# A change to a kernel

A Trainium2 kernel in raw Bass. Each change is traced through the code before it is run; then its result is given, and at the end why.

## The inputs

From the reference program:

~~~python
D_MODEL = 1024
BATCH = 1
SEQ = 2048
DEPTH = 1
N_MIXERS = 2
N_LRU = (DEPTH + N_MIXERS - 1) // N_MIXERS
N_SSD = DEPTH // N_MIXERS
CONV_W = 4
EPS = 1e-6
LRU_WIDTH = D_MODEL
LRU_HEADS = 8
LRU_BLOCK = LRU_WIDTH // LRU_HEADS
LRU_C = 8.0
SSD_D_INNER = 2 * D_MODEL
SSD_HEAD_DIM = 64
SSD_HEADS = SSD_D_INNER // SSD_HEAD_DIM
SSD_GROUPS = 4
SSD_HPG = SSD_HEADS // SSD_GROUPS
SSD_STATE = 128
SSD_CHUNK = 128
SSD_CONV_DIM = SSD_D_INNER + 2 * SSD_GROUPS * SSD_STATE
SSD_IN_DIM = SSD_D_INNER + SSD_CONV_DIM + SSD_HEADS
N_EXPERTS = 16
N_EXPERT_GROUPS = 4
EXPERTS_PER_GROUP = N_EXPERTS // N_EXPERT_GROUPS
TOP_K = 2
D_EXPERT = D_MODEL // 4
kernel_name = "hybrid_rglru_ssd_grouped_moe_adaln"
~~~

The reference program's inputs, by name, type and shape:

~~~text
x: float32 [1, 2048, 1024]
c: float32 [1, 1024]
ada_w: float32 [1, 1024, 6144]
ada_b: float32 [1, 6144]
norm1_g: float32 [1, 1024]
norm2_g: float32 [1, 1024]
lru_w_in: float32 [1, 1024, 2048]
lru_conv_w: float32 [1, 4, 1024]
lru_conv_b: float32 [1, 1024]
lru_wa: float32 [1, 8, 128, 128]
lru_ba: float32 [1, 1024]
lru_wx: float32 [1, 8, 128, 128]
lru_bx: float32 [1, 1024]
lru_lambda: float32 [1, 1024]
lru_w_out: float32 [1, 1024, 1024]
ssd_w_in: float32 [0, 1024, 5152]
ssd_conv_w: float32 [0, 4, 3072]
ssd_conv_b: float32 [0, 3072]
ssd_dt_bias: float32 [0, 32]
ssd_a_log: float32 [0, 32]
ssd_d: float32 [0, 32]
ssd_norm_g: float32 [0, 2048]
ssd_w_out: float32 [0, 2048, 1024]
router_w: float32 [1024, 16]
router_b: float32 [16]
moe_w_gate: float32 [1, 16, 1024, 256]
moe_w_up: float32 [1, 16, 1024, 256]
moe_w_down: float32 [1, 16, 256, 1024]
final_norm_g: float32 [1024]
~~~

## The kernel

This version passes the check below. Parts that the changes do not touch are left out, as marked.

~~~python
import concourse.bass as bass
from concourse import mybir
from contextlib import ExitStack
F32 = mybir.dt.float32
F32R = mybir.dt.float32r
I32 = mybir.dt.int32
ALU = mybir.AluOpType
ACT = mybir.ActivationFunctionType
AX = mybir.AxisListType
ds = bass.ds
P = 128
D = 1024
S = 2048
KD = D // P
NT = S // P
NB = 512
EPS = 1e-6
LRU_C = 8.0
CONV = 4
VROWS = 4 + CONV + 3
HALF = S // 2
E = 16
# ... lines 23 to 25 left out
TOPK = 2
MAXB = S * TOPK // P + E
LEAD = 3
WE = KD * 2 * FE + FE // P * D
SLOTS = E * S
LESS = 3
SKIP = 1 << 17
RING = 8
def at_least(it, k):
    return not isinstance(it, int) or it >= k
# ... lines 36 to 49 left out
def norm_and_lru(nc, sem, cst, io, cond, y_dram, mod_dram, slots):
    ctx = ExitStack()
    with ctx:
        at32 = lambda: -(-nc.sbuf_base // 32) * 32
        def sb(n, s, d=F32):
            at[n] = at32()
            return ctx.enter_context(nc.sbuf_tensor(n, s, d))
        at = {}
        over = lambda n, s, base, skip=0: nc.alloc_sbuf_tensor_at(n, s, F32, offset=at[base] + 4 * skip)
# ... lines 59 to 65 stand in the diff
        gw = sb("gate_w", [P, 2, P])
        gwh, gwl = sb("gate_w_hi", [P, 2, P], F32R), sb("gate_w_lo", [P, 2, P], F32R)
        vec, dec = sb("v_cols", [P, VROWS, KD]), sb("decay", [P, 2, KD])
# ... lines 69 to 74 stand in the diff
        zero = sb("zero3", [P, CONV - 1])
        XB, TR, TI, A, T, M, GE = [sb(n, [P, HALF]) for n in ("XB", "TR", "TI", "A", "T", "M", "GE")]
        XBh, XBl = sb("XBh", [P, NB], F32R), sb("XBl", [P, NB], F32R)
        carry = sb("carry", [P, 1])
# ... lines 79 to 86 stand in the diff
        px = [ps("px0", [P, NB]), ps("px1", [P, NB])]
        pg = [ps("pg0", [P, NB]), ps("pg1", [P, NB])]
# ... lines 89 to 94 stand in the diff
        x_in = [sem(f"x_in{u}") for u in range(len(XT))]
# ... lines 96 to 102 stand in the diff
        gw_in = sem("gw_in")
        s_a, s_b = sem("sp_a"), sem("sp_b")
        gw_hi_done, gw_lo_done, xbh_done, xbl_done = [sem(n) for n in ("gw_hi_done", "gw_lo_done", "xbh_done", "xbl_done")]
        x_mm, g_mm, gate_mm = sem("x_mm"), sem("g_mm"), sem("gate_mm")
        xu_ready, halo_ready, tap0, tap1, tap2, conv = [sem(n) for n in
                                                       ("xu_ready", "halo_ready", "tap0", "tap1", "tap2", "conv")]
        tr_ready, ti_ready, a_ready, sq_ready, m_ready = [sem(n) for n in
                                                          ("tr_ready", "ti_ready", "a_ready", "sq_ready", "m_ready")]
        root_ready, ix_ready, b_ready, scan_ready, carried, gelu, y_ready, y_out = [sem(n) for n in
                          ("root_ready", "ix_ready", "b_ready", "scan_ready", "carried", "gelu", "y_ready", "y_out")]
# ... lines 113 to 119 left out
        NH = HALF // NB
# ... lines 121 to 128 left out
        def _(sp):
            def load_gate(j):
                sp.nop(nofuse=True)
                sp.dma_start(raw["g"][:], w_v[:, :, ds(j * P, P)]).then_inc(raw_in["g"], 16)
            def load_gw(j):
                sp.nop(nofuse=True)
                sp.dma_start(gw[:, 0], io["lru_wa"][0, ds(j, 1)].rearrange("o i q -> (o i) q")).then_inc(gw_in, 16)
                sp.dma_start(gw[:, 1], io["lru_wx"][0, ds(j, 1)].rearrange("o i q -> (o i) q")).then_inc(gw_in, 16)
            def store_y(j, h):
                sp.wait_ge(y_ready, 2 * j + h + 1)
                sp.nop(nofuse=True)
                sp.dma_start(y_v[:, ds(j, 1), h * TH:(h + 1) * TH, :].rearrange("p o t n -> p (o t) n"),
                             M[:].rearrange("p (t n) -> p t n", n=P)).then_inc(y_out, 16)
            def fill_pads(j):
                sp.nop(nofuse=True)
                for i in range(E // KD):
                    for t in slots:
                        sp.dma_start(t[ds(j * (E // KD * S) + i * S, P), :], io["x"][0, 0:P, :]).then_inc(pad_filled, 16)
            def body(j, last):
                if not last:
                    sp.wait_ge(lo_done["x"], j + 1)
                    sp.dma_start(raw["x"][:], w_v[:, :, ds(j * P + (D + P), P)]).then_inc(raw_in["x"], 16)
# ... lines 151 to 154 left out
                if at_least(j, 1):
# ... lines 156 to 160 left out
            assert KD == 4 * D // NB
            def load_bias(m):
                sp.nop(nofuse=True)
                sp.dma_start(mrow[:], io["ada_b"][0:1, ds(m * NB + 2 * D, NB)]).then_inc(bias_in, 16)
            def store_mod(m):
                sp.wait_ge(mrow_ready, m + 1)
                sp.nop(nofuse=True)
                sp.dma_start(mod_dram[0:1, ds(m * NB, NB)], mrow[:]).then_inc(mo, 16)
                sp.wait_ge(mo, m * 16 + 16)
            def load_tile(it):
                if it >= XR:
# ... lines 172 to 178 stand in the diff
                     (io["norm1_g"][0], KD)]
            r0 = 0
# ... lines 181 to 193 stand in the diff
            store_mod(KD - 1)
            sp.wait_ge(y_out, 16 * 2 * KD)
            sp.wait_ge(pad_filled, 16 * 2 * E)
        @block.scalar
        def _(act):
            ada_v = io["ada_w"][0].rearrange("(p k) n -> p k n", k=KD)
            for q in range(KD // 2):
                act.dma_start(ada[:, 2 * q:2 * q + 2], ada_v[:, 2 * q:2 * q + 2, 0:2 * D]).then_inc(ada_in[q], 16)
# ... lines 202 to 208 stand in the diff
                act.wait_ge(ssq_ready, it)
                nc.scalar.activation(junk[:], xt[it % XR][:], ACT.Square, accum_out=ssq[:, it:it + 1]).then_inc(ssq_ready, 1)
# ... lines 211 to 265 stand in the diff
                nc.scalar.activation(TR[:, n * NB:(n + 1) * NB], pr[:], ACT.Tanh, scale=0.5,
                                     bias=gb[:, 0, ds(j, 1)]).then_inc(tr_ready, 1)
                act.nop(nofuse=True)
                nc.scalar.activation(TI[:, n * NB:(n + 1) * NB], pi[:], ACT.Tanh, scale=0.5,
                                     bias=gb[:, 1, ds(j, 1)]).then_inc(ti_ready, 1)
            def decay(hh, j, first):
                act.wait_ge(tr_ready, (hh + 1) * NH)
                if not first:
                    act.wait_ge(scan_ready, hh)
                act.nop(nofuse=True)
                nc.scalar.activation(T[:], TR[:], ACT.Tanh, scale=dec[:, 0, ds(j, 1)], bias=dec[:, 0, ds(j, 1)])
                act.nop(nofuse=True)
                nc.scalar.activation(A[:], TR[:], ACT.Exp, scale=dec[:, 1, ds(j, 1)], bias=dec[:, 1, ds(j, 1)])\
                    .then_inc(a_ready, 1)
                act.wait_ge(a_ready, hh + 1)
# ... lines 281 to 292 stand in the diff
            def branch(j, hh, n, begins, ends):
                c = hh * NH + n
# ... lines 295 to 301 stand in the diff
                    act.wait_ge(ix_ready, hh)
                act.nop(nofuse=True)
                nc.scalar.activation(XB[:, n * NB:(n + 1) * NB], xu[:, n, 0:NB], ACT.Identity,
                                     scale=cw[:, 0, ds(j, 1)], bias=cb[:, ds(j, 1)]).then_inc(tap0, 1)
            def halo(c, n, ends_channel):
                if not (isinstance(c, int) and c == 0):
                    act.wait_ge(conv, c)
                tail = zero[:] if ends_channel else xu[:, n, NB:]
                nc.scalar.activation(xu[:, 1 - n, 0:CONV - 1], tail, ACT.Copy).then_inc(halo_ready, 1)
            def high_xb(c, n):
# ... lines 312 to 314 left out
                nc.scalar.activation(XBh[:], XB[:, n * NB:(n + 1) * NB], ACT.Copy).then_inc(xbh_done, 1)
            def body(j, last):
                begins = not at_least(j, 1)
                for h in range(2):
                    hh = 2 * j + h
                    c = hh * NH
                    before = not (begins and h == 0)
                    jp = j if h == 1 else j - 1
                    if h == 0 and not begins:
                        act.wait_ge(g_mm, 4 * j)
                        convert("g", j)
                    if before:
                        gates_out(c - 1, 1, jp)
                    if h == 0 and not begins:
                        act.wait_ge(gw_in, 32 * (j + 1))
                        act.wait_ge(gate_mm, 4 * j)
# ... lines 331 to 344 stand in the diff
                    branch(j, hh, 1, begins, last)
# ... lines 346 to 354 stand in the diff
                        act.wait_ge(s_b, 13)
                    if before:
# ... lines 357 to 369 stand in the diff
        def _(dve):
            nc.vector.memset(zero[:], 0.0).then_inc(cond_ready, 1)
            dve.wait_ge(cth_ready, 1)
# ... lines 373 to 376 left out
            def weigh(k):
                if k % 2 == 0:
                    dve.wait_ge(ada_in[k // 2], 16)
                dve.wait_ge(acc_step, k)
                if k == 0:
                    nc.vector.tensor_scalar(acc[:], ada[:, 0], cond[:, 0:1], None, ALU.mult).then_inc(acc_step, 1)
                else:
                    nc.vector.scalar_tensor_tensor(acc[:], ada[:, k], cond[:, k:k + 1], acc[:], ALU.mult, ALU.add)\
                        .then_inc(acc_step, 1)
            def diagonal(it):
                dve.wait_ge(std_ready, it + 1)
                nc.vector.reciprocal(rstd[:, it:it + 1], std[:, it:it + 1]).then_inc(diag_ready, 1)
                dve.wait_ge(diag_ready, 2 * it + 1)
                if it >= NDIAG:
                    dve.wait_ge(turned, it - NDIAG + 1)
                if it < FIRST_SCALED:
                    nc.vector.tensor_scalar(diag[:, it % NDIAG], cst["ident"][:], rstd[:, it:it + 1], None, ALU.mult)\
                        .then_inc(diag_ready, 1)
                else:
                    nc.vector.tensor_scalar(xt[it % XR][:], xt[it % XR][:], rstd[:, it:it + 1], None, ALU.mult)\
                        .then_inc(diag_ready, 1)
            def columns():
                dve.wait_ge(rows_and_sums, 2)
                nc.vector.tensor_tensor(vec[:, 8:10], pg[1][:, 0:2 * KD].rearrange("p (a k) -> p a k", k=KD), vec[:, 8:10],
                                        ALU.add).then_inc(vec_ready, 1)
# ... lines 402 to 420 stand in the diff
            def low_gates(j):
                dve.wait_ge(gw_hi_done, j + 1)
                nc.vector.tensor_tensor(gwl[:], gw[:], gwh[:].bitcast(F32), ALU.subtract).then_inc(gw_lo_done, 1)
            weigh(0)
# ... lines 425 to 460 stand in the diff
            nc.vector.tensor_tensor(sp_t[:, 4], sp_t[:, 4], sp_t[:, 5], ALU.add).then_inc(s_b, 1)
            dve.wait_ge(s_b, 5)
            nc.vector.tensor_tensor(sp_t[:, 3], sp_t[:, 3], sp_t[:, 1], ALU.mult).then_inc(s_b, 1)
            nc.vector.reciprocal(sp_t[:, 5], sp_t[:, 4]).then_inc(s_b, 1)
# ... lines 465 to 476 stand in the diff
                nc.vector.tensor_tensor(M[:], M[:], GE[:], ALU.mult).then_inc(y_ready, 1)
            def mod_row(m):
                dve.wait_ge(msum, m + 1)
# ... lines 480 to 492 left out
            def scan(hh, starts, first):
                dve.wait_ge(b_ready, hh + 1)
                if not first:
# ... lines 496 to 500 left out
            def taps(j, c, n):
                xb = XB[:, n * NB:(n + 1) * NB]
                dve.wait_ge(tap0, c + 1)
                for w, before, done in ((1, None, tap1), (2, tap1, tap2), (3, tap2, conv)):
                    if before is not None:
                        dve.wait_ge(before, c + 1)
                    nc.vector.scalar_tensor_tensor(xb, xu[:, n, w:w + NB], cw[:, w, ds(j, 1)], xb,
                                                   ALU.mult, ALU.add).then_inc(done, 1)
            def low_xb(c, n):
# ... lines 510 to 512 left out
                nc.vector.tensor_tensor(XBl[:], XB[:, n * NB:(n + 1) * NB], XBh[:].bitcast(F32), ALU.subtract).then_inc(xbl_done, 1)
            def body(j, last):
                begins = not at_least(j, 1)
                for h in range(2):
                    hh = 2 * j + h
                    c = hh * NH
                    before = not (begins and h == 0)
                    if h == 0 and not begins:
                        low_weights("g", j)
                    if before:
                        gated_input(hh - 1)
                    if h == 0 and not begins:
                        low_gates(j)
                    if before:
                        root_arg(hh - 1)
# ... lines 528 to 551 stand in the diff
            scan_input(2 * KD - 1)
            scan(2 * KD - 1, False, False)
            finish(2 * KD)
        @block.gpsimd
        def _(pool):
            ada_v = io["ada_w"][0].rearrange("(p k) n -> p k n", k=KD)
            KH = KD // 4
            NM = 4 * D // NB
            def load(m, q):
# ... lines 561 to 570 stand in the diff
                    if k % KH == 0:
                        pool.wait_ge(stg_in[q % 2], m * 32 + 16 * (q // 2 + 1))
                    if k == 0:
                        if at_least(m, 1):
                            pool.wait_ge(msum, m)
                        pool.nop(nofuse=True)
                        nc.gpsimd.tensor_scalar(macc[:], stg[:, q % 2, k % KH], cond[:, k:k + 1], 0.0, ALU.mult, ALU.add).then_inc(ma, 1)
                        continue
                    pool.wait_ge(ma, m * KD + k)
                    pool.nop(nofuse=True)
                    nc.gpsimd.tensor_scalar(mtmp[:], stg[:, q % 2, k % KH], cond[:, k:k + 1], 0.0, ALU.mult, ALU.add).then_inc(mt, 1)
                    pool.wait_ge(mt, m * (KD - 1) + k)
                    nc.gpsimd.tensor_tensor(macc[:], macc[:], mtmp[:], ALU.add).then_inc(ma, 1)
                    if k % KH == KH - 1:
# ... lines 585 to 587 left out
                        elif not last:
# ... lines 589 to 593 left out
        @block.tensor
        def _(pe):
# ... lines 596 to 602 stand in the diff
                        last = nc.tensor.matmul(dst, rows, diag[:, it % NDIAG], start=True, stop=True)
                    else:
                        last = nc.tensor.transpose(dst, rows, cst["ident"][:])
# ... lines 606 to 624 stand in the diff
                return last
            def body(j, last):
                def gates(h, n):
                    c = (2 * j + h) * NH + n
                    if h == 0 and n == 0:
                        pe.wait_ge(gw_lo_done, j + 1)
                    pe.wait_ge(xbl_done, c + 1)
# ... lines 632 to 638 stand in the diff
                        last_mm = nc.tensor.matmul(dst[:], gwl[:, g], XBh[:], start=False, stop=True)
                    last_mm.then_inc(gate_mm, 1)
                def mod_sum():
                    pe.wait_ge(ma, KD * j + KD)
                    if at_least(j, 1):
                        pe.wait_ge(mrow_ready, j)
                    nc.tensor.matmul(pmod[:], cst["ones"][:], macc[:], start=True, stop=True).then_inc(msum, 1)
                for h in range(2):
# ... lines 647 to 671 stand in the diff
DOWN = KD * 2 * FE
NQ = 4
# ... lines 674 to 677 left out
def load_quarter(sp, io, w, raws, i, q):
    raw, arrived = raws[q][:], w["in"][q]
    src = lambda t: io[t][0, expert_at(i)].rearrange("(k p) f -> p k f", p=P)
    if q == NQ - 1:
        sp.dma_start(raw.rearrange("p (k n) -> p k n", n=D), src("moe_w_down")).then_inc(arrived, 16)
    else:
        ks = slice(QAT[q] // (2 * FE), QAT[q + 1] // (2 * FE))
        dst = raw.rearrange("p (k a f) -> p k a f", a=2, f=FE)
        sp.dma_start(dst[:, :, 0], src("moe_w_gate")[:, ks]).then_inc(arrived, 16)
        sp.dma_start(dst[:, :, 1], src("moe_w_up")[:, ks]).then_inc(arrived, 16)
def out_and_route(nc, ctx, sem, cst, io, dr, tab, w, g2row):
    if True:
        sb = lambda n, s, d=F32: ctx.enter_context(nc.sbuf_tensor(n, s, d))
        ps = lambda n, s: ctx.enter_context(nc.psum_tensor(n, s, F32))
# ... lines 692 to 696 left out
        w["over"] = lambda name, shape, slot, d=F32, skip=0: nc.alloc_sbuf_tensor_at(name, shape, d, offset=at + 4 * (slot * D + skip))
# ... lines 698 to 700 left out
        ssq, var, root0, part, rstd = [sb(n, [P, 2]) for n in ("b_ssq", "b_var", "b_root0", "b_part", "b_rstd")]
# ... lines 702 to 707 left out
        GT = 2
# ... lines 709 to 713 left out
        posf, later = sb("posf", [P, TOPK, GT]), sb("later", [P, TOPK, GT])
# ... lines 715 to 723 left out
        first, sole, second, flag = [sb(n, [P, MAXB]) for n in ("d_first", "d_sole", "d_second", "d_flag")]
# ... lines 725 to 727 left out
        pt = ps("b_pt", [P, D])
# ... lines 729 to 732 left out
        w.update(nhalf=nhalf, consts=consts, CONSTS=CONSTS)
# ... lines 734 to 740 left out
        w.update(sent=sent, sent_x=sent_x, tabled=tabled)
        yhi, ylo, mm, gated, resid = sem("b_yhi"), sem("b_ylo"), sem("b_mm"), sem("b_gated"), sem("b_resid")
        sqd, root_step, rooted, scaled, shifted = sem("b_sq"), sem("b_root_step"), sem("b_rooted"), sem("b_scaled"), sem("b_shifted")
        turned, hT_ready, routed, logit = sem("b_turned"), sem("b_hT_s"), sem("b_routed"), sem("b_logit")
# ... lines 745 to 790 left out
        def out_scalar(act):
            def high(it):
                u = it % 2
                act.wait_ge(y_in[u], it // 2 * 16 + 16)
                if it >= 2:
                    act.wait_ge(mm, it - 1)
                nc.scalar.activation(yh[u][:], yt[:, u], ACT.Copy).then_inc(yhi, 1)
            def squares(it):
                act.wait_ge(resid, it + 1)
                if it >= 2:
                    act.wait_ge(rooted, it - 1)
                nc.scalar.activation(gy[:], x2[:, it % RING], ACT.Square, scale=1.0 / 32,
                                     accum_out=ssq[:, it % 2:it % 2 + 1]).then_inc(sqd, 1)
            def evacuate(it):
                act.wait_ge(turned, it + 1)
                if it >= 1:
                    act.wait_ge(routed, it)
                else:
                    act.wait_ge(cols_ready, 5)
                nc.scalar.activation(hT[:], pt[:], ACT.Copy).then_inc(hT_ready, 1)
# ... lines 811 to 813 left out
            def high_w(q):
                act.wait_ge(w["in"][q], 16 * QLOADS[q])
                dst = w["hi"][:, QAT[q]:QAT[q + 1]] if q < NQ - 1 else w["dn"][:, 0:WE - DOWN]
                nc.scalar.activation(dst, w["raw"][q][:], ACT.Copy).then_inc(w["hi_done"], 1)
            high(0)
            for k in range(KD):
                act.wait_ge(wr_in[k // 2], 32)
                nc.scalar.activation(wo_hi[:, k], wr[:, k], ACT.Copy).then_inc(wo_h, 1)
# ... lines 822 to 838 left out
        def out_vector(dve):
# ... lines 840 to 845 left out
            def low(it):
                u = it % 2
                dve.wait_ge(yhi, it + 1)
                if it >= 2:
                    dve.wait_ge(mm, it - 1)
                v.tensor_tensor(yl[u][:], yt[:, u], yh[u][:].bitcast(F32), ALU.subtract).then_inc(ylo, 1)
# ... lines 852 to 867 left out
            def scale(it):
# ... lines 869 to 880 left out
            def softmax_in(g):
                done(v.tensor_reduce(mx[:], lg[:], AX.X, ALU.max))
                v.tensor_tensor(work[:], lg[:], wide(mx[:], E), ALU.subtract).then_inc(exp_in, 1)
# ... lines 884 to 932 left out
            for k in range(KD):
                dve.wait_ge(wo_h, k + 1)
                v.tensor_tensor(wo_lo[:, k], wr[:, k], wo_hi[:, k].bitcast(F32), ALU.subtract).then_inc(wo_l, 1)
# ... lines 936 to 940 left out
            v.tensor_reduce(shw[:], rwm[:].rearrange("p k e -> p e k"), AX.X, ALU.add).then_inc(cols_ready, 1)
# ... lines 942 to 947 left out
            def low_w(q):
                dve.wait_ge(w["hi_done"], q + 1)
                wcols = slice(QAT[q], QAT[q + 1])
                v.tensor_tensor(w["lo"][:, wcols], w["raw"][q][:], w["hi"][:, wcols].bitcast(F32),
                                ALU.subtract).then_inc(w["lo_done"][q % 2], 1)
# ... lines 953 to 1018 left out
            v.scalar_tensor_tensor(tab["convert"][:], sole[:], 128.0, eb[:], ALU.mult, ALU.add).then_inc(tabled, 1)
            dve.wait_ge(tabled, 1)
        def out_gpsimd(pool):
# ... lines 1022 to 1060 left out
            def shift(it):
# ... lines 1062 to 1101 left out
        def out_tensor(pe):
            def main(it, half, ks):
                u = it % 2
                for k in ks:
                    for h in (range(2) if half is None else (half,)):
                        tok, hcols = slice(k * P, (k + 1) * P), slice(h * NB, (h + 1) * NB)
# ... lines 1108 to 1111 left out
                        last = nc.tensor.matmul(po[u][:, hcols], yl[u][:, tok], wo_hi[:, k, hcols], start=False, stop=(k == KD - 1))
                return last
            def turn(it):
                pe.wait_ge(resid, it + 1)
                if it >= 1:
                    pe.wait_ge(hT_ready, it)
                for k in range(KD):
                    last = nc.tensor.transpose(pt[:, k * P:(k + 1) * P], x2[:, it % RING, k * P:(k + 1) * P], cst["ident"][:])
                last.then_inc(turned, 1)
            def route(it):
# ... lines 1122 to 1124 left out
                for k in range(KD):
                    last = nc.tensor.matmul(pl[:, 0:E], hT[:, k * P:(k + 1) * P], rwm[:, k], start=(k == 0), stop=(k == KD - 1))
# ... lines 1127 to 1131 left out
                nc.tensor.matmul(prank[:, 1, 0:GT * E], cst["ones"][:], m2d, start=True, stop=True).then_inc(ranked, 1)
# ... lines 1133 to 1136 left out
            nc.tensor.matmul(prank[:, 0, 0:E], cst["ones"][:], shw[:], start=True, stop=True).then_inc(shw_sum, 1)
# ... lines 1138 to 1155 left out
def experts(nc, ctx, sem, cst, io, tab, w, dr, g2row, out):
    if True:
        sb = lambda n, s, d=F32: ctx.enter_context(nc.sbuf_tensor(n, s, d))
        over = w["over"]
# ... lines 1160 to 1165 left out
        squares = over("e_sq", [P, D + 1], 9)
# ... lines 1167 to 1174 left out
        ssq, root0, part, rstd = [sb(n, [P, 1]) for n in ("e_ssq", "e_root0", "e_part", "e_rstd")]
# ... lines 1176 to 1183 left out
        gathered, turned, xh_ready, xl_ready = sem("gathered"), sem("e_turned"), sem("xh_ready"), sem("xl_ready")
        gu_mm, th_ready, tmp_ready, av_ready = sem("gu_mm"), sem("th_ready"), sem("tmp_ready"), sem("av_ready")
        av_turned, ah_ready = sem("av_turned"), sem("ah_ready")
        d_mm, y_ready = sem("d_mm"), sem("ey_ready")
        KF = FE // P
# ... lines 1189 to 1217 left out
        def low_w(dve, word):
            dues, e, off, before = word
# ... lines 1220 to 1226 left out
        def expert_gpsimd(pool):
# ... lines 1228 to 1244 left out
            def weigh(b, first=False):
                if first:
                    pool.wait_ge(fg_in, 16)
                else:
                    pool.wait_ge(out_done, b * 16)
                pool.wait_ge(acc_ready, b + 1)
                pool.nop(nofuse=True)
                nc.gpsimd.tensor_copy(idx_o[:], recs[:, ds(b, 1), 1]).then_inc(idx_o_ready, 1)
                pool.wait_ge(scaled_row, b + 1)
                nc.gpsimd.tensor_tensor(ob[:], obs[:], fg[:], ALU.mult).then_inc(out_ready, 1)
# ... lines 1255 to 1295 left out
        def expert_scalar(act):
# ... lines 1297 to 1341 left out
            def high_w(b, first=False):
                dues, e, off, before = convert_word(act, b)
# ... lines 1344 to 1417 left out
        def expert_vector(dve):
# ... lines 1419 to 1454 left out
            low = lambda b: low_w(dve, convert_word(dve, b))
# ... lines 1456 to 1491 left out
        def expert_tensor(pe):
            def turn(b):
                if isinstance(b, int) and b < LEAD:
                    pe.wait_ge(gathered, (b + 1) * 16)
                else:
                    pe.wait_ge(gathered, b * 32 + (32 - 16 * LEAD))
                for k in range(KD):
                    last = nc.tensor.transpose(tp[:, k * P:(k + 1) * P], xg[:, k * P:(k + 1) * P], cst["ident"][:])
                last.then_inc(turned, 1)
# ... lines 1501 to 1505 left out
            def gate_up(b, first=False, turn_before=False):
# ... lines 1507 to 1509 left out
                for k in range(KD):
# ... lines 1511 to 1515 left out
                    tok = slice(k * P, (k + 1) * P)
# ... lines 1517 to 1521 left out
                    last = nc.tensor.matmul(gu[:], xl[:, tok], hi, start=False, stop=(k == KD - 1))
# ... lines 1523 to 1559 left out
def build(nc, io, out):
    ctx = ExitStack()
    with ctx:
        sb = lambda n, s, d=F32: ctx.enter_context(nc.sbuf_tensor(n, s, d))
        sem = lambda n: ctx.enter_context(nc.semaphore(n))
        cst = {"ident": sb("ident", [P, P]), "ones": sb("ones", [P, P]), "eps": sb("eps", [P, 1])}
# ... lines 1566 to 1568 left out
        dr = {"y": y_dram, "mod": mod_dram,
              "rec": nc.dram_tensor("rec_scratch", (SLOTS, 4), I32, kind="Internal").ap(),
              "h": nc.dram_tensor("hn2_slots", (SLOTS, D), F32, kind="Internal").ap(),
              "x2": nc.dram_tensor("x2_slots", (SLOTS, D), F32, kind="Internal").ap()}
# ... lines 1573 to 1589 left out
        w = {"raw": [sb(f"w_raw{q}", [P, QAT[q + 1] - QAT[q]]) for q in range(2)], "in": [sem(f"raw_in{q}") for q in range(NQ)],
             "hi_done": sem("w_hi_done"), "lo_done": [sem("w_lo_done0"), sem("w_lo_done1")]}
# ... lines 1592 to 1644 left out
~~~

## The check

Each version is built for the chip and then run in the instruction-level simulator with its race detector on. The run must end, and the outputs must be finite and agree with the reference within bounds. A version can fail by a data race, a semaphore race, a deadlock, NaN or inf, wrong values, a read of memory that it has not written, or a refusal by the build. The simulator fills memory that was never written with NaN and refuses most reads of bytes that still belong to an earlier tile.

## Change 1, to the kernel above

~~~diff
--- before.py
+++ after.py
@@ -59,7 +59,6 @@
         ps = lambda n, s: ctx.enter_context(nc.psum_tensor(n, s, F32))
         hT_hi, hT_lo = sb("hT_hi", [P, KD, S], F32R), sb("hT_lo", [P, KD, S], F32R)
         ada = over("n_ada", [P, KD, 2 * D], "hT_hi")
-        zT = over("n_zT", [P, KD, S], "hT_lo")
         raw = {"x": sb("raw_x", [P, KD, P]), "g": sb("raw_g", [P, KD, P])}
         whi = {"x": sb("wx_hi", [P, KD, P], F32R), "g": sb("wg_hi", [P, KD, P], F32R)}
         wlo = {"x": sb("wx_lo", [P, KD, P], F32R), "g": sb("wg_lo", [P, KD, P], F32R)}
@@ -69,6 +68,7 @@
         lam, cb, gb, cw = vec[:, 0], vec[:, 1], vec[:, 2:4], vec[:, 4:4 + CONV]
         shift, scale, norm_g = vec[:, 8], vec[:, 9], vec[:, 10]
         sp_t = sb("sp_t", [P, 6, KD])
+        bias, part = sb("in_bias", [P, 2, KD]), sb("bias_part", [P, P])
         ct, cth = sb("n_c", [P, KD]), sb("n_cth", [P, KD])
         ssq, std, rstd = [sb(n, [P, NT]) for n in ("n_ssq", "n_std", "n_rstd")]
         xu = sb("xu", [P, 2, CONV - 1 + NB])
@@ -79,8 +79,9 @@
         stg = sb("stg", [P, 2, KD // 4, NB])
         mtmp = sb("mtmp", [P, NB])
         macc = sb("macc", [P, NB])
+        shifted = {True: over("w_shifted0", [P, KD, P], "stg"), False: over("w_shifted", [P, KD, P], "GE")}
         XT = ("A", "T", "M", "GE", "TI")
-        XR, NDIAG, FIRST_SCALED = len(XT), 4, 5
+        XR, NDIAG, FIRST_SCALED = len(XT), 4, 4
         acc = over("n_acc", [P, 2 * D], "stg")
         vrow, diag = over("v_rows", [VROWS * KD, P], "mtmp"), over("n_diag", [P, NDIAG, P], "macc")
         xt = [over("n_x_" + n, [P, D], n) for n in XT]
@@ -89,6 +90,7 @@
         pt = [ps("n_pt0", [P, D]), ps("n_pt1", [P, D])]
         pr, pi = pt[0][:, 0:NB], pt[0][:, NB:]
         pmod, junk = pt[1][:, 0:NB], TR
+        pbias = {True: pg[1][:, 4 * KD:4 * KD + 2], False: pt[1][:, NB:NB + 2]}
         mrow = sb("mod_row", [1, NB])
         raw_in = {"x": sem("raw_x_in"), "g": sem("raw_g_in")}
         c_in, rows_in, ada_in = sem("c_in"), sem("rows_in"), [sem(f"ada_in{k}") for k in range(KD // 2)]
@@ -96,7 +98,7 @@
         cth_ready, cond_ready, acc_step = sem("cth_ready"), sem("cond_ready"), sem("acc_step")
         rows_and_sums, vec_ready = sem("rows_and_sums"), sem("vec_ready")
         ssq_ready, std_ready, diag_ready = [sem(n) for n in ("ssq_ready", "std_ready", "diag_ready")]
-        turned, zT_ready, v_dve, v_act = sem("turned"), sem("zT_ready"), sem("v_dve"), sem("v_act")
+        turned, prepared, bias_mm, bias_ready = sem("turned"), sem("w_prepared"), sem("bias_mm"), sem("bias_ready")
         hi_ready, lo_ready = sem("hi_ready"), sem("lo_ready")
         hi_done = {"x": sem("wx_hi_done"), "g": sem("wg_hi_done")}
         lo_done = {"x": sem("wx_lo_done"), "g": sem("wg_lo_done")}
@@ -172,7 +174,6 @@
                     sp.wait_ge(turned, it - XR + 1)
                 sp.dma_start(xt[it % XR][:], io["x"][0, it * P:(it + 1) * P, :]).then_inc(x_in[it % XR], 16)
             sp.dma_start(ct[:], io["c"][0].rearrange("(p k) -> p k", k=KD)).then_inc(c_in, 16)
-            load_tile(0)
             by_row = lambda a: a.rearrange("(r n) -> r n", n=P)
             rows = [(io[n][0], KD) for n in ("lru_lambda", "lru_conv_b", "lru_ba", "lru_bx")]
             rows += [(io["lru_conv_w"][0].rearrange("w d -> (w d)"), CONV * KD), (io["ada_b"][0, 0:2 * D], 2 * KD),
@@ -181,13 +182,12 @@
             for src, n in rows:
                 sp.dma_start(vrow[r0:r0 + n, :], by_row(src)).then_inc(rows_in, 16)
                 r0 += n
-            for it in range(1, XR):
-                load_tile(it)
             sp.dma_start(raw["x"][:], w_v[:, :, D:D + P]).then_inc(raw_in["x"], 16)
             load_gate(0)
             load_gw(0)
             load_bias(0)
-            for it in range(XR, NT):
+            sp.wait_ge(ada_in[2], 16)
+            for it in range(NT):
                 load_tile(it)
             channels(sp, body)
             store_y(KD - 1, 1)
@@ -202,7 +202,7 @@
             act.wait_ge(c_in, 16)
             nc.scalar.activation(cth[:], ct[:], ACT.Tanh, scale=0.5).then_inc(cth_ready, 1)
             def convert(br, j):
-                act.wait_ge(raw_in[br], 16 * (j + 1))
+                act.wait_ge(prepared, 6 * j + (2 if br == "x" else 5))
                 nc.scalar.activation(whi[br][:], raw[br][:], ACT.Copy).then_inc(hi_done[br], 1)
             def squares(it):
                 act.wait_ge(x_in[it % XR], it // XR * 16 + 16)
@@ -211,55 +211,49 @@
                 act.wait_ge(ssq_ready, it + 1)
                 nc.scalar.activation(std[:, it:it + 1], ssq[:, it:it + 1], ACT.Sqrt, scale=1.0 / D,
                                      bias=cst["eps"][:]).then_inc(std_ready, 1)
-            def evacuate(it):
+            def high(it):
+                if it == 0:
+                    act.wait_ge(acc_step, KD)
                 act.wait_ge(turned, it + 1)
-                nc.scalar.activation(zT[:, :, it * P:(it + 1) * P], pt[it % 2][:].rearrange("p (k n) -> p k n", k=KD),
-                                     ACT.Copy).then_inc(zT_ready, 1)
-            def finish_group(g):
-                toks = slice(g * NB, (g + 1) * NB)
-                act.wait_ge(vec_ready, 3)
-                act.wait_ge(zT_ready, (g + 1) * NB // P)
-                for m in range(KD // 2):
-                    e, o = 2 * m, 2 * m + 1
-                    nc.scalar.activation(zT[:, o, toks], zT[:, o, toks], ACT.Identity, scale=scale[:, o:o + 1],
-                                         bias=shift[:, o:o + 1]).then_inc(v_act, 1)
-                    act.wait_ge(v_dve, g * KD // 2 + m + 1)
-                    nc.scalar.activation(hT_hi[:, e, toks], zT[:, e, toks], ACT.Copy).then_inc(hi_ready, 1)
-                    act.wait_ge(v_act, g * KD // 2 + m + 1)
-                    nc.scalar.activation(hT_hi[:, o, toks], zT[:, o, toks], ACT.Copy).then_inc(hi_ready, 1)
-            for it in range(4):
-                squares(it)
-            evacuate(0)
-            squares(4)
-            evacuate(1)
-            convert("x", 0)
-            evacuate(2)
-            squares(5)
-            evacuate(3)
-            convert("g", 0)
-            act.wait_ge(gw_in, 32)
-            nc.scalar.activation(gwh[:], gw[:], ACT.Copy).then_inc(gw_hi_done, 1)
-            squares(6)
+                nc.scalar.activation(hT_hi[:, :, it * P:(it + 1) * P], pt[it % 2][:].rearrange("p (k n) -> p k n", k=KD),
+                                     ACT.Copy).then_inc(hi_ready, 1)
+            def bias_column(br, j):
+                a = 0 if br == "x" else 1
+                act.wait_ge(bias_mm, 2 * j + a + 1)
+                act.nop(nofuse=True)
+                nc.scalar.activation(bias[:, a, ds(j, 1)], pbias[not at_least(j, 1)][:, a:a + 1], ACT.Copy)\
+                    .then_inc(bias_ready, 1)
+                act.wait_ge(bias_ready, 2 * j + a + 1)
             act.wait_ge(vec_ready, 1)
             nc.scalar.activation(sp_t[:, 0], lam, ACT.Abs).then_inc(s_a, 1)
             act.wait_ge(s_a, 1)
             nc.scalar.activation(sp_t[:, 1], sp_t[:, 0], ACT.Exp, scale=-1.0).then_inc(s_a, 1)
-            evacuate(4)
-            squares(7)
-            squares(8)
-            finish_group(0)
-            for it in range(5, 8):
-                evacuate(it)
-            for it in range(9, 12):
-                squares(it)
-            finish_group(1)
             act.wait_ge(s_b, 1)
             nc.scalar.activation(sp_t[:, 3], sp_t[:, 2], ACT.Ln).then_inc(s_a, 1)
             act.wait_ge(cond_ready, 1)
             nc.scalar.activation(xu[:, 0, 0:CONV - 1], zero[:], ACT.Copy).then_inc(halo_ready, 1)
-            evacuate(8)
-            evacuate(9)
-            squares(12)
+            squares(0)
+            squares(1)
+            squares(2)
+            act.wait_ge(gw_in, 32)
+            nc.scalar.activation(gwh[:], gw[:], ACT.Copy).then_inc(gw_hi_done, 1)
+            squares(3)
+            high(0)
+            high(1)
+            squares(4)
+            high(2)
+            high(3)
+            convert("x", 0)
+            squares(5)
+            high(4)
+            squares(6)
+            high(5)
+            squares(7)
+            high(6)
+            convert("g", 0)
+            high(7)
+            squares(8)
+            squares(9)
             def gates_out(c, n, j):
                 act.wait_ge(gate_mm, c + 1)
                 act.nop(nofuse=True)
@@ -281,12 +275,16 @@
                 if not first:
                     act.wait_ge(y_out, 16 * hh)
                 nc.scalar.activation(M[:], A[:], ACT.Square).then_inc(sq_ready, 1)
-            def gelus(hh, first):
+            def gelus(hh, j, first, later):
+                if later is not None:
+                    act.wait_ge(prepared, later)
                 for n in range(NH):
                     act.wait_ge(g_mm, hh * NH + n + 1)
                     if n == 0 and not first:
                         act.wait_ge(y_ready, hh)
-                    nc.scalar.activation(GE[:, n * NB:(n + 1) * NB], pg[n][:], ACT.Gelu_apprx_tanh).then_inc(gelu, 1)
+                    act.nop(nofuse=True)
+                    nc.scalar.activation(GE[:, n * NB:(n + 1) * NB], pg[n][:], ACT.Gelu_apprx_tanh,
+                                         bias=bias[:, 1, ds(j, 1)]).then_inc(gelu, 1)
             def root(hh):
                 act.wait_ge(m_ready, hh + 1)
                 nc.scalar.activation(M[:], T[:], ACT.Sqrt, scale=0.25).then_inc(root_ready, 1)
@@ -295,7 +293,8 @@
                 act.wait_ge(x_mm, c + 1)
                 if not (begins and c < 2):
                     act.wait_ge(conv, c - 1)
-                nc.scalar.activation(xu[:, n, CONV - 1:], px[n][:], ACT.Copy).then_inc(xu_ready, 1)
+                act.nop(nofuse=True)
+                nc.scalar.activation(xu[:, n, CONV - 1:], px[n][:], ACT.Identity, bias=bias[:, 0, ds(j, 1)]).then_inc(xu_ready, 1)
                 act.wait_ge(xu_ready, c + 1)
                 act.wait_ge(halo_ready, c + 1)
                 if n == 0 and not (begins and c == 0):
@@ -331,14 +330,16 @@
                         nc.scalar.activation(gwh[:], gw[:], ACT.Copy).then_inc(gw_hi_done, 1)
                     if before:
                         decay(hh - 1, jp, begins and h == 1)
-                        gelus(hh - 1, begins and h == 1)
+                        gelus(hh - 1, jp, begins and h == 1, 6 * j + 6 if h == 0 else None if last else 6 * j + 9)
+                    if h == 0:
+                        bias_column("x", j)
                     branch(j, hh, 0, begins, last)
                     halo(c, 0, False)
                     if begins and h == 0:
-                        squares(13)
-                        evacuate(10)
-                        evacuate(11)
-                        squares(14)
+                        high(8)
+                        high(9)
+                        squares(10)
+                        squares(11)
                     if before:
                         root(hh - 1)
                     high_xb(c, 0)
@@ -346,9 +347,18 @@
                     if not (last and h == 1):
                         halo(c + 1, 1, h == 1)
                     if begins and h == 0:
+                        high(10)
+                        squares(12)
+                        high(11)
+                        squares(13)
+                        high(12)
+                        squares(14)
+                        high(13)
                         squares(15)
-                        for it in range(12, NT):
-                            evacuate(it)
+                        high(14)
+                        high(15)
+                    if h == 0:
+                        bias_column("g", j)
                     if h == 1 and not last:
                         convert("x", j + 1)
                     if h == 0 and begins:
@@ -357,13 +367,10 @@
                         act.wait_ge(b_ready, hh)
                     gates_out(c, 0, j)
                     high_xb(c + 1, 1)
-                    if begins and h == 0:
-                        finish_group(2)
-                        finish_group(3)
                 if last:
                     gates_out(4 * KD - 1, 1, j)
                     decay(2 * KD - 1, j, False)
-                    gelus(2 * KD - 1, False)
+                    gelus(2 * KD - 1, j, False, None)
                     root(2 * KD - 1)
             channels(act, body)
         @block.vector
@@ -402,19 +409,24 @@
                 dve.wait_ge(vec_ready, 2)
                 nc.vector.scalar_tensor_tensor(scale, scale, 1.0, norm_g, ALU.add, ALU.mult).then_inc(vec_ready, 1)
                 dve.wait_ge(vec_ready, 3)
-            def finish_group(g):
-                toks = slice(g * NB, (g + 1) * NB)
-                dve.wait_ge(zT_ready, (g + 1) * NB // P)
-                def value(k):
-                    nc.vector.tensor_scalar(zT[:, k, toks], zT[:, k, toks], scale[:, k:k + 1], shift[:, k:k + 1],
-                                            ALU.mult, ALU.add).then_inc(v_dve, 1)
-                value(0)
-                for k in range(KD):
-                    if k % 2 == 0 and k + 2 < KD:
-                        value(k + 2)
-                    dve.wait_ge(hi_ready, g * KD + k + 1)
-                    nc.vector.tensor_tensor(hT_lo[:, k, toks], zT[:, k, toks], hT_hi[:, k, toks].bitcast(F32),
-                                            ALU.subtract).then_inc(lo_ready, 1)
+            def low(it):
+                dve.wait_ge(hi_ready, it + 1)
+                toks = slice(it * P, (it + 1) * P)
+                nc.vector.tensor_tensor(hT_lo[:, :, toks], pt[it % 2][:].rearrange("p (k n) -> p k n", k=KD),
+                                        hT_hi[:, :, toks].bitcast(F32), ALU.subtract).then_inc(lo_ready, 1)
+            by_key = lambda a: a.unsqueeze(2).to_broadcast([P, KD, P])
+            def scale_weights(br, j):
+                i = 6 * j + (0 if br == "x" else 3)
+                dve.wait_ge(raw_in[br], 16 * (j + 1))
+                if br == "g" or at_least(j, 1):
+                    dve.wait_ge(prepared, i)
+                nc.vector.tensor_tensor(shifted[not at_least(j, 1)][:], raw[br][:], by_key(shift), ALU.mult).then_inc(prepared, 1)
+                dve.wait_ge(prepared, i + 1)
+                nc.vector.tensor_tensor(raw[br][:], raw[br][:], by_key(scale), ALU.mult).then_inc(prepared, 1)
+            def bias_sums(br, j):
+                if br == "g" or at_least(j, 1):
+                    dve.wait_ge(bias_mm, 2 * j + (0 if br == "x" else 1))
+                nc.vector.tensor_reduce(part[:], shifted[not at_least(j, 1)][:].rearrange("p k n -> p n k"), AX.X, ALU.add).then_inc(prepared, 1)
             def low_weights(br, j):
                 dve.wait_ge(hi_done[br], j + 1)
                 nc.vector.tensor_tensor(wlo[br][:], raw[br][:], whi[br][:].bitcast(F32), ALU.subtract).then_inc(lo_done[br], 1)
@@ -425,36 +437,14 @@
             dve.wait_ge(rows_and_sums, 1)
             nc.vector.tensor_copy(vec[:].rearrange("p r k -> p (r k)"), pg[0][:, 0:VROWS * KD]).then_inc(vec_ready, 1)
             weigh(1)
-            diagonal(0)
-            weigh(2)
-            diagonal(1)
-            weigh(3)
-            diagonal(2)
-            weigh(4)
-            weigh(5)
-            diagonal(3)
-            diagonal(4)
-            weigh(6)
-            weigh(7)
-            low_weights("x", 0)
-            diagonal(5)
-            low_weights("g", 0)
-            low_gates(0)
-            diagonal(6)
-            columns()
-            diagonal(7)
-            finish_group(0)
-            for it in range(8, 12):
-                diagonal(it)
             dve.wait_ge(s_a, 2)
             nc.vector.tensor_scalar(sp_t[:, 2], sp_t[:, 1], 1.0, None, ALU.add).then_inc(s_b, 1)
-            finish_group(1)
-            diagonal(12)
-            diagonal(13)
+            weigh(2)
             dve.wait_ge(s_b, 1)
             nc.vector.tensor_scalar(sp_t[:, 4], sp_t[:, 2], -1.0, None, ALU.add).then_inc(s_b, 1)
             dve.wait_ge(s_b, 2)
             nc.vector.tensor_scalar(sp_t[:, 5], sp_t[:, 4], 0.0, None, ALU.is_equal).then_inc(s_b, 1)
+            weigh(3)
             dve.wait_ge(s_b, 3)
             dve.wait_ge(s_a, 3)
             nc.vector.tensor_tensor(sp_t[:, 3], sp_t[:, 3], sp_t[:, 5], ALU.add).then_inc(s_b, 1)
@@ -465,12 +455,42 @@
             dve.wait_ge(s_b, 7)
             nc.vector.tensor_tensor(sp_t[:, 3], sp_t[:, 3], sp_t[:, 5], ALU.mult).then_inc(s_b, 1)
             nc.vector.tensor_scalar(sp_t[:, 0], lam, -1.0, 0.0, ALU.mult, ALU.max).then_inc(s_b, 1)
+            weigh(4)
             dve.wait_ge(s_b, 9)
             nc.vector.tensor_tensor(sp_t[:, 3], sp_t[:, 3], sp_t[:, 0], ALU.add).then_inc(s_b, 1)
             dve.wait_ge(s_b, 10)
             nc.vector.tensor_scalar(dec[:, 0], sp_t[:, 3], LRU_C / 2, None, ALU.mult).then_inc(s_b, 1)
             nc.vector.tensor_scalar(dec[:, 1], sp_t[:, 3], -LRU_C / 2, None, ALU.mult).then_inc(s_b, 1)
             nc.vector.tensor_scalar(gb, gb, 0.5, None, ALU.mult).then_inc(s_b, 1)
+            weigh(5)
+            diagonal(0)
+            diagonal(1)
+            weigh(6)
+            weigh(7)
+            diagonal(2)
+            diagonal(3)
+            low(0)
+            low(1)
+            columns()
+            scale_weights("x", 0)
+            low(2)
+            bias_sums("x", 0)
+            low(3)
+            diagonal(4)
+            low_weights("x", 0)
+            diagonal(5)
+            low(4)
+            diagonal(6)
+            low(5)
+            scale_weights("g", 0)
+            diagonal(7)
+            low(6)
+            bias_sums("g", 0)
+            low_weights("g", 0)
+            low_gates(0)
+            low(7)
+            diagonal(8)
+            diagonal(9)
             def finish(hh):
                 dve.wait_ge(carried, hh)
                 dve.wait_ge(gelu, hh * NH)
@@ -528,24 +548,42 @@
                     taps(j, c, 0)
                     if before:
                         scan_input(hh - 1)
+                    if begins and h == 0:
+                        low(8)
+                        low(9)
+                        diagonal(10)
+                        diagonal(11)
                     low_xb(c, 0)
-                    if begins and h == 0:
-                        diagonal(14)
                     if before:
                         scan(hh - 1, h == 1, begins and h == 1)
                     taps(j, c + 1, 1)
                     if begins and h == 0:
+                        low(10)
+                        diagonal(12)
+                        low(11)
+                        diagonal(13)
+                        low(12)
+                        diagonal(14)
+                        low(13)
                         diagonal(15)
+                        low(14)
+                        low(15)
                     if h == 1 and not last:
                         low_weights("x", j + 1)
                     low_xb(c + 1, 1)
-                    if begins and h == 0:
-                        finish_group(2)
-                        finish_group(3)
                     if before:
                         finish(hh)
+                    if h == 0 and not last:
+                        if before:
+                            dve.wait_ge(y_ready, hh)
+                        scale_weights("x", j + 1)
+                        bias_sums("x", j + 1)
                     if h == 1:
                         mod_row(j)
+                        if not last:
+                            dve.wait_ge(y_ready, hh)
+                            scale_weights("g", j + 1)
+                            bias_sums("g", j + 1)
             channels(dve, body)
             gated_input(2 * KD - 1)
             root_arg(2 * KD - 1)
@@ -561,10 +599,10 @@
                 pool.dma_start(stg[:, q % 2], ada_v[:, q * KH:(q + 1) * KH, ds(m * NB + 2 * D, NB)])\
                     .then_inc(stg_in[q % 2], 16)
             pool.wait_ge(cond_ready, 3)
-            pool.wait_ge(rows_and_sums, 2)
+            pool.wait_ge(prepared, 6)
             load(0, 0)
             load(0, 1)
-            pool.wait_ge(turned, NT)
+            pool.wait_ge(turned, NDIAG)
             def body(m, last):
                 for k in range(KD):
                     q = k // KH
@@ -596,7 +634,7 @@
             def turn(it):
                 pe.wait_ge(diag_ready, 2 * it + 2)
                 if it >= 2:
-                    pe.wait_ge(zT_ready, it - 1)
+                    pe.wait_ge(lo_ready, it - 1)
                 for k in range(KD):
                     rows, dst = xt[it % XR][:, k * P:(k + 1) * P], pt[it % 2][:, k * P:(k + 1) * P]
                     if it < FIRST_SCALED:
@@ -606,19 +644,23 @@
                 last.then_inc(turned, 1)
             pe.wait_ge(rows_in, 16 * 7)
             nc.tensor.transpose(pg[0][:, 0:VROWS * KD], vrow[:], cst["ident"][0:VROWS * KD, 0:VROWS * KD]).then_inc(rows_and_sums, 1)
-            for it in range(5):
-                turn(it)
+            turn(0)
+            turn(1)
             pe.wait_ge(acc_step, KD)
             for b in range(2 * KD):
                 last = nc.tensor.matmul(pg[1][:, b:b + 1], acc[:, b * P:(b + 1) * P], cst["ones"][:, 0:1], start=True, stop=True)
             last.then_inc(rows_and_sums, 1)
-            for it in range(5, 8):
+            for it in range(2, 5):
                 turn(it)
+            def bias_column(br, j):
+                a = 0 if br == "x" else 1
+                nc.tensor.matmul(pbias[not at_least(j, 1)][:, a:a + 1], part[:], cst["ones"][:, 0:1],
+                                 start=True, stop=True).then_inc(bias_mm, 1)
             def project(br, dst, tok, fresh=False):
+                if fresh:
+                    pe.wait_ge(lo_ready, (tok + NB) // P)
                 for k in range(KD):
                     cols = slice(tok, tok + NB)
-                    if fresh:
-                        pe.wait_ge(lo_ready, tok // NB * KD + k + 1)
                     nc.tensor.matmul(dst[:], whi[br][:, k], hT_hi[:, k, cols], start=(k == 0), stop=False)
                     nc.tensor.matmul(dst[:], whi[br][:, k], hT_lo[:, k, cols], start=False, stop=False)
                     last = nc.tensor.matmul(dst[:], wlo[br][:, k], hT_hi[:, k, cols], start=False, stop=(k == KD - 1))
@@ -632,7 +674,7 @@
                     if at_least(j, 1) or c >= 1:
                         pe.wait_ge(ti_ready, c)
                     else:
-                        pe.wait_ge(zT_ready, NT - 1)
+                        pe.wait_ge(lo_ready, NT)
                     for g, dst in ((0, pr), (1, pi)):
                         nc.tensor.matmul(dst[:], gwh[:, g], XBh[:], start=True, stop=False)
                         nc.tensor.matmul(dst[:], gwh[:, g], XBl[:], start=False, stop=False)
@@ -647,25 +689,35 @@
                     hh = 2 * j + h
                     if h == 0:
                         pe.wait_ge(lo_done["x"], j + 1)
+                        if not at_least(j, 1):
+                            bias_column("x", j)
                     for n in range(NH):
                         if at_least(j, 1) or h:
                             pe.wait_ge(xu_ready, hh * NH + n - 1)
                         project("x", px[n], (h * NH + n) * NB, not at_least(j, 1)).then_inc(x_mm, 1)
+                        if h == 0 and n == 0 and at_least(j, 1):
+                            pe.wait_ge(prepared, 6 * j + 6)
+                            bias_column("g", j)
                         if h == 0 and not at_least(j, 1):
-                            turn(8 + 2 * n)
-                            turn(9 + 2 * n)
+                            for it in range(5 + 3 * n, 8 + 3 * n):
+                                turn(it)
                     if h == 1:
-                        if not at_least(j, 1):
-                            pe.wait_ge(zT_ready, NT)
                         mod_sum()
+                        if not last:
+                            pe.wait_ge(prepared, 6 * j + 9)
+                            bias_column("x", j + 1)
                     if h == 0:
                         pe.wait_ge(lo_done["g"], j + 1)
                     for n in range(NH):
                         if at_least(j, 1) or h:
                             pe.wait_ge(gelu, hh * NH + n - 1)
+                        if h == 0 and n == 0 and not at_least(j, 1):
+                            bias_column("g", j)
+                        if h == 0 and n == 1 and not at_least(j, 1):
+                            pe.wait_ge(bias_ready, 2)
                         project("g", pg[n], (h * NH + n) * NB).then_inc(g_mm, 1)
                         if h == 0 and n == 0 and not at_least(j, 1):
-                            for it in range(12, NT):
+                            for it in range(11, NT):
                                 turn(it)
                         gates(h, n)
             channels(pe, body)
~~~

### Trace

1. Hunks in order.
- `zT` is dropped; `bias`, `part` (64 + 512 bytes) and `shifted` (over `stg`, later `GE`) are added.
- `FIRST_SCALED` goes from 5 to 4.
- `pbias` becomes two columns: pg[1] columns 32-33 for j=0, then pt[1] columns 512-513, the second bank of pt[1].
- Three semaphores go (`zT_ready`, `v_dve`, `v_act`) and three come (`prepared`, `bias_mm`, `bias_ready`).
- SP: all x tiles load after `ada_in[2]`.
- Scalar: `high` replaces `evacuate`/`finish_group`; `bias_column` is added; `gelus` and `branch` take a bias.
- Vector: `low`, `scale_weights` and `bias_sums` are added and the prologue is reordered.
- Pool waits `prepared` 6 and `turned` 4.
- PE: turns are rescheduled, bias matmuls are added, and `project` waits on whole tiles of `lo_ready`.

2. Is the arithmetic kept? `part` holds the sum over k of raw*shift. A matmul with a ones column sums partitions and gives one bias per output column. Weights carry `scale`, so the projection of z plus bias equals the old one. The halo starts from `zero`, and later halos copy biased `xu`. Gelu receives `bias[:, 1, ds(j, 1)]`. Values agree.

3. Do the overlays collide? `n_ada` fills `hT_hi` (8*2048 floats each); `high(0)` waits `acc_step` 8, so ada has been read. `shifted[True]` lies on `n_acc`, but `columns()` first waits `rows_and_sums` 2, after the matmuls that read acc. Pool loads `stg` only after `prepared` 6, which is `bias_sums("g", 0)`. Pool writes `macc` after `turned` 4, and only tiles 0-3 use `diag`. These close.

4. Counts of `prepared`: x0 gives 1, 2, 3; g0 gives 4, 5, 6; x1 gives 7, 8, 9; g1 gives 10, 11, 12. `convert` waits 6j+2 or 6j+5, the scaled raw. `gelus` in h=1 waits 6j+9, after `bias_sums("x", j+1)` has read GE; in h=0 it waits 6j+6. DVE waits `y_ready` hh before it writes GE again. At j=0, GE last held tile 13, and `low(15)` already implies `turned` 16. `part` is rewritten only after `bias_mm` 2j or 2j+1. These orders hold.

5. Can the prologue deadlock? PE runs turn 0 and 1 (DVE diagonals 0 and 1 precede `weigh(6)`), then the sums after `acc_step` 8, then turns 2-4. turn(4) needs `lo_ready` 3 and diagonal(4); both precede `low_weights("x", 0)`. ACT `high(3)` needs turn(3), which needs low(1). PE then issues bias x, `project` with `lo_ready` 4, and turns 5-7. DVE diagonals 5-7 follow ACT squares 5-7, whose tiles need `turned` 1-3. `bias_sums("g", 0)` needs `bias_mm` 1, already reachable.

6. Body 0: turns 8-10 follow the second x projection (`lo_ready` 8). turn(10) needs low(8), which sits after `taps(j, c, 0)`; its tap0 needs x_mm 1 and is free. Turns 11-15 follow the first g projection. turn(13) needs low(11) and diagonal(13), fed by squares(13) after high(11). turn(15) needs low(13) and diagonal(15). `gates(0,0)` waits `lo_ready` 16. ACT reaches `bias_column("g", 0)` with `bias_mm` 2 already issued, so PE's `bias_ready` 2 is met. No cycle.

7. Later channels: `bias_sums("g", j+1)` needs `bias_mm` 2j+3, from PE in h=1 after `prepared` 6j+9, which DVE gave in h=0. `bias_sums("x", j+1)` needs 2j+2, from PE after the first x projection. No cycle. Part of SP's body, where the gate reload stands, is left out, so that point is not judged.

8. PSUM bank of `pbias[True]`: PE writes column 32 for x, ACT reads it, then PE writes column 33 for g. Is g after ACT's read? turn(10) waits `lo_ready` 9, low(8) follows `taps(0)`, tap0 follows ACT `branch`, and `branch` follows `bias_column("x")`. Ordered. The second g projection overwrites pg[1] after `bias_ready` 2. That bank is safe in channel 0.

9. Same question for `pbias[False]`, j=1. PE writes column 0 in body 0, h=1. ACT reads it in body 1, h=0, after `gates_out`, `decay(1)` and `gelus(1)`. PE in body 1, h=0 waits `lo_done["x"]` 2 and `xu_ready` 3, projects into px[0], waits `prepared` 12, and writes column 1 of the same bank. `xu_ready` 3 comes from branch c=2 of body 0. `prepared` 12 comes from DVE at the end of body 0, which waited `bias_mm` 3 (PE's own matmul), not `bias_ready` 3. `lo_done["x"]` 2 is also from body 0.

10. Does anything else order ACT's read before PE's g write? The only PE wait on `bias_ready` is `pe.wait_ge(bias_ready, 2)`, guarded by `not at_least(j, 1)`. `gates` waits that follow ACT come later in PE's stream. So the ACT read of pt[1] column 512 and the PE write of column 513 have no order, in every channel from j=1. The bytes differ, but the bank and all four quadrants are shared. The Trainium skill's PSUM page says that a TensorE write and a ScalarE read of one bank and quadrant collide even at disjoint columns, and must be guarded by bank.

11. The reverse pair: PE's x column for j+1, in h=1, against ACT's read of g column j. PE has passed `gates(0,1)` with `xbl_done` 4j+2, fed by `high_xb(c+1,1)` after `bias_column("g")`. That one is ordered.

12. Operand rules: `low` has one PSUM input and one SBUF input; the bias matmul writes fp32 PSUM; the scalar reads are legal. Growth of 576 bytes is small.

13. Weighing: values, counts and liveness hold. The one fault found is the unordered bank sharing between `bias_column("g", j)` on PE and `bias_column("x", j)` on ACT for j>=1. A check by bank reports it at channel 1; a purely bytewise check would let it through. The forecast is a data race.

Verdict before the run: it fails with a data race (chance of passing: 35 in 100).

### Result

The version failed with a data race.

~~~text
PsumBankConflict: PSUM bank conflict (core 0): Activation READ(n_pt1) and the earlier PE WRITE(n_pt1) both use PSUM bank 7, partitions 0-31, and nothing orders them: the earlier instruction is PE instruction #390 and engine Activation is only synchronized with PE instructions through #365.
Prior Instruction I-2078 :  PE Matmult wait:S[w_prepared]>=R[PE_tmp_2075] out=[dt.float32@n_pt1_set+513:[[1024, 128], [1, 1]]] in=[dt.float32@ones_set:[[128, 128], [1, 1]], dt.float32@bias_part_set:[[128, 128], [1, 128]]] start_tensor_calc=True stop_tensor_calc=True tile_size=(128, 128) tile_position=(0, 0)  update:S[bias_mm]++1
Current Instruction I-584 : ACT Activation out=[dt.float32@in_bias_set:R[Activation_tmp_582][[16, 128], [1, 1]]] in=[dt.float32@n_pt1_set+512:[[1024, 128], [1, 1]], 0, 1, 0] func=ActivationFunctionType.Copy  update:S[bias_ready]++1
~~~

## Trying a fix

Steps 9 and 10 found it. PE #390 wrote n_pt1+513, the g column of `pbias[False]`. ACT I-584 then read +512, the x column, while synchronized with PE only through #365. PE must wait for `bias_ready` 2j+1 before `bias_column("g", j)`.

~~~diff
--- before.py
+++ after.py
@@ -697,4 +697,5 @@
                         project("x", px[n], (h * NH + n) * NB, not at_least(j, 1)).then_inc(x_mm, 1)
                         if h == 0 and n == 0 and at_least(j, 1):
+                            pe.wait_ge(bias_ready, 2 * j + 1)
                             pe.wait_ge(prepared, 6 * j + 6)
                             bias_column("g", j)
~~~

The g write now follows ACT's x read, and ACT's g read already waits for `bias_mm` 2j+2, so bank 7 has one user at a time. ACT reaches the x read with gate sums and g projections of the previous body only, so no cycle appears. `bias_ready` counts are sequential on ACT. The remaining risk is a later fault hidden by this stop, such as the x write of the next channel resting on `xbl_done` or a left-out gate reload. Chance of passing: 80 in 100.

The patched version passed the check.

The pass confirms the one added wait in the simulator; the patched version was not run on a chip. It cures the fault. It gives up an overlap: PE's g column and second x projection now stand behind ACT's `decay`, `gelus` and x read. The cause's "PE must wait for `bias_ready` 2j+1" is too strong: `xu_ready` 4j+1, raised by ACT after that read, would also order the write. No other printed place needs mending.

## Why change 1 failed

The rule is the one in the Trainium skill's PSUM page: a TensorE write and a ScalarE read in one bank and quadrant need an order even on disjoint columns. That page says hardware does not arbitrate, flags an error and mostly gives the reader wrong data, so on a chip the bias that ACT reads could be wrong if the two overlap (not run).

Before the change there were no bias columns, and in the printed lines the second half of `pt[1]` held only what `turn` writes, ordered by `zT_ready`.

The trace in hindsight. The trace's forecast of a data race was right, and steps 9 and 10 decided it.

Step 11's order recounts correctly: `gates(0, 1)` has c = 4j+1 and waits `xbl_done` 4j+2.

The result settles the doubt in step 13 whether the checker goes by bank or by byte: by bank. Step 7 left the gate reload open, since those lines of SP's body are not printed; the pass of the patched version shows no deadlock there in the simulator.

To carry over. When results in PSUM share a bank and a quadrant, check that any two accesses to them by different engines are ordered, directly or through a chain of other waits, even where the columns differ. A wait for the buffer that feeds a write does not by itself order that write against another engine's read of a neighbouring column.
